# A change to a kernel

A Trainium2 kernel in raw Bass. Each change is traced through the code before it is run; then its result is given, and at the end why.

## The inputs

From the reference program:

~~~python
D_MODEL = 1024
BATCH = 1
SEQ = 512
DEPTH = 1
D_MIX = D_MODEL
D_LRU = D_MIX // 2
LRU_HEADS = 8
LRU_HEAD_DIM = D_LRU // LRU_HEADS
CONV_WIDTH = 4
LRU_C = 8.0
D_FOURIER = D_MIX - D_LRU
FOURIER_GROUPS = 4
FOURIER_GROUP_DIM = D_FOURIER // FOURIER_GROUPS
D_IN_PROJ = 2 * D_LRU + D_FOURIER
N_EXPERTS = 16
CAPACITY_FACTOR = 2
D_FF_EXPERT = 2 * D_MODEL
EPS = 1e-6
CHUNK = 64
LEFT_CHUNKS = 8
BAND_CHUNKS = LEFT_CHUNKS + 1
BAND = BAND_CHUNKS * CHUNK
N_HEADS = 8
HEAD_DIM = 64
ATTN_WIDTH = N_HEADS * HEAD_DIM
MAX_REL = 128
N_REL = CHUNK + MAX_REL
ATTN_SCALE = 1.0 / math.sqrt(HEAD_DIM)
NEG_INF = -1e30
SSM_WIDTH = 512
SSM_GROUP = 16
SSM_GROUPS = SSM_WIDTH // SSM_GROUP
SSM_STATE = 64
DT_MIN = 0.001
DT_MAX = 0.1
NORM_EPS = 1e-6
IN_COLS = 4 * ATTN_WIDTH + 2 * SSM_WIDTH + 2 * D_MODEL
SPLITS = list(np.cumsum([ATTN_WIDTH, ATTN_WIDTH, ATTN_WIDTH, ATTN_WIDTH, SSM_WIDTH, SSM_WIDTH, D_MODEL])[:])
_drawn_inputs = setup_inputs
def setup_inputs(seed=0):
    out = dict(first_inputs(seed))
    for name, value in second_inputs(seed + 1).items():
        if name != "x":
            out[name + "_2"] = value
    return out
def setup_inputs(seed=0):
    import zlib
    import numpy as np
    out = dict(_drawn_inputs(seed))
    spreads = {}
    factors = {'norm1_g': 3.136,
     'conv_b': 2.914,
     'lru_ba_f': 8.0,
     'lru_bx_f': 8.0,
     'lru_ba_b': 8.0,
     'lru_bx_b': 8.0,
     'norm2_g': 3.665,
     'normf_g': 2.712,
     'norm_gain_2': 8.0,
     'rel_bias_2': 8.0,
     'ssm_a_re_2': 64.0,
     'ssm_a_im_2': 64.0,
     'ssm_log_dt_2': 64.0,
     'ssm_b_re_2': 64.0,
     'ssm_b_im_2': 64.0,
     'ssm_c_re_2': 64.0,
     'ssm_c_im_2': 64.0,
     'b_glu_2': 53.947,
     'gate_bias_2': 40.359,
     'final_gain_2': 7.792}
    for name, (base, spread) in spreads.items():
        noise = np.random.default_rng([zlib.crc32(name.encode()), seed]).standard_normal(out[name].shape)
        drawn = base * np.exp(spread * noise) if base else spread * noise
        out[name] = __import__('jax').numpy.asarray(drawn.astype(out[name].dtype))
    for name, factor in factors.items():
        out[name] = (out[name] * factor).astype(out[name].dtype)
    return out
~~~

## The kernel

This version passes the check below. Parts that the changes do not touch are left out, as marked.

~~~python
from contextlib import ExitStack
import numpy as np
import concourse.bass as bass
from concourse import mybir
f32, f32r = mybir.dt.float32, mybir.dt.float32r
ALU = mybir.AluOpType
ACT = mybir.ActivationFunctionType
AX = mybir.AxisListType.X
P = 128
S = 512
D = 1024
TT = S // P
KT = D // P
# ... lines 14 to 41 left out
UNIT = 2048
RING = 12
RING2 = 3
B1_UNITS = 12
WIDE = 2 * UNIT
E_UNITS = 12
WIDE_RING = RING // 2
EARLY = 3
MOE_RING = WIDE_RING + EARLY
LENT, EXTRA = 5, 10
TURN = 3
FIRST = (0, 1, 3, 2, 4, 5)
# ... lines 54 to 57 left out
MOE_END = B1_UNITS + NE * E_UNITS
COLS = [("g1", KT), ("g2", KT), ("gb2", KT), ("conv_w", CONV * CT), ("conv_b", CT),
# ... lines 60 to 71 left out
class Jobs:
    def __init__(self, bank_full, unit_used):
        self.bank_full, self.unit_used = bank_full, unit_used
        self.uses, self.told, self.of, self.turn = [0] * 8, [0] * 8, {}, 0
    def add(self, name, bank=None, unit=None):
        if bank is None:
            bank = self.turn
            self.turn = (self.turn + 1) % 8
        if unit is None:
            self.told[bank] += 1
            end = (self.bank_full[bank], self.told[bank])
        else:
            end = (self.unit_used, unit + 1)
        self.of[name] = (bank, self.uses[bank], end)
        self.uses[bank] += 1
# ... lines 87 to 92 left out
def build(nc, x, cols_d, cst_d, wbd_d, w_in, dft_s, w_out, w_gate, w_up, w_down, gf_d, w_in2, relp,
          bc_d, w_glu, w_ao, w_so, w_out2, gfin_d, out, u_dram, y_dram, x_dram, l_dram):
    with ExitStack() as ctx:
# ... lines 96 to 111 left out
        ring = [area(f"ring{s}", s * UNIT, UNIT) for s in range(RING)]
        ring_r = [area_r(f"ring{s}_r", s * UNIT, UNIT) for s in range(RING)]
        wide = [area(f"wide{s}", s * WIDE, WIDE) for s in range(WIDE_RING)]
        xres = area("xres", RING * UNIT, TT, D)
# ... lines 116 to 120 left out
        hT_lo2 = area_r("hT_lo2", RING * UNIT, KT, S)
        extra = area("extra", ends["xres"], WIDE)
# ... lines 123 to 138 left out
        hi_b1 = ring_r[4:6] + [area_r(f"hi{i}", ends["conv"] + i * UNIT, UNIT) for i in range(2)]
        mix_hi = [hT_hi[:, g, :] for g in range(CT)] + [area_r(f"mix_hi{g}", 3 * UNIT + g * S, S) for g in range(CT)]
# ... lines 141 to 169 left out
        slot_x2 = area("slot_x2", 11 * UNIT, 512)
        chosenT = area_r("chosenT", ends["gsel"], S)
        slot_hi, slot_lo = (area_r(n, ends["th"] + i * 512, 512) for i, n in enumerate(("slot_hi", "slot_lo")))
        lent = area("lent", ends["xinT"], WIDE)
        assert ends["lent"] == ends["eo"]
        first_rows = area("first_rows", ends["gsel"], 512)
        early = [area(f"early{EARLY - 1}", ends["nrm"], WIDE)]
        early += [area(f"early{i}", ends["eo"] + i * WIDE, WIDE) for i in range(EARLY - 1)]
        xT = [area("xT_a", ends["mixT"], KT // 2, S), area("xT_b", ends["gt"], KT // 2, S)]
        qT = area("qT", 0 * UNIT, CT, S)
        kT = area("kT", 1 * UNIT, CT, S)
        v_s = area("v_s", 2 * UNIT, TT, LRU)
        zaT = area("zaT", 3 * UNIT, CT, S)
        zsT = area("zsT", 11 * UNIT, CT, S)
        gaT = area("gaT", 6 * UNIT, KT, S)
        assert ends["gaT"] <= RING * UNIT
        hi_b2 = [ring_r[s] for s in B2_HI]
        att_a = area("att_a", ends["xres"], 10 * P)
        att_b = area("att_b", ends["att_a"], 6 * P)
        att_c = area("att_c", 8 * UNIT, 4 * P)
        pT_b = area("pT_b", ends["att_c"], 10 * P)
        assert ends["pT_b"] <= 9 * UNIT
# ... lines 192 to 215 left out
        gfb = area("gfb", ends[f"early{EARLY - 2}"], D)
        prep = area("prep", ends["wext"], 24, GP)
        prot = area("prot", ends["prep"], 2, GP, NCH // 2)
        assert ends["gsT"] <= ends["toep"] and ends["prot"] <= ends["toep"]
        za_hi = area_r("za_hi", ends["pT"], CT, S)
        y_hi = area_r("y_hi", ends["za_hi"], CT, S)
        ga_hi = area_r("ga_hi", ends["pT"], KT, S)
        ys_hi = area_r("ys_hi", ends["bbd"], CT, S)
        za_lo, y_lo, ys_lo, ga_lo = (area_r(f"{n}_lo", ends[n] - w * S, w, S)
                                     for n, w in (("zaT", CT), ("qT", CT), ("kT", CT), ("gaT", KT)))
        assert ends["ga_hi"] <= ends["bbd"]
        yT = qT
        ysT = kT
        pTs = (pT, pT_b)
        ATT = [[(att_a, 0), (att_a, P), (att_a, 3 * P), (att_a, 6 * P)],
               [(att_c, 3 * P), (att_b, 4 * P), (att_c, 0), (att_b, 0)]]
        def att_tile(h, q):
            v, at = ATT[h % 2][q]
            return v[:, at:at + (q + 1) * P]
        bank = [ctx.enter_context(nc.psum_tensor(f"bank{b}", [P, 512], f32)) for b in range(8)]
        def sem(name):
            return ctx.enter_context(nc.semaphore(name))
# ... lines 238 to 243 stand in the diff
        x_saved, x_back = sem("x_saved"), sem("x_back")
        bank_full = [sem(f"bank_full{b}") for b in range(8)]
        bank_read = [sem(f"bank_read{b}") for b in range(8)]
        x_in = [sem(f"x_in{t}") for t in range(TT)]
        cols_in, cst_in, gf_in, rel_in = sem("cols_in"), sem("cst_in"), sem("gf_in"), sem("rel_in")
        bc_in, gfin_in = sem("bc_in"), sem("gfin_in")
        dve_step, act_step, pool_step = sem("dve_step"), sem("act_step"), sem("pool_step")
        square_sum, root_mean, normed = sem("square_sum"), sem("root_mean"), sem("normed")
        folded = sem("folded")
        pad_zero, halves, lam_ln, k_ready = (
            sem("pad_zero"), sem("halves"), sem("lam_ln"), sem("k_ready"))
        swap_in, decay_ready, gate_squared = sem("swap_in"), sem("decay_ready"), sem("gate_squared")
        conv_ready, acts_ready, m2_ready, root_ready, lru_done = (
            sem("conv_ready"), sem("acts_ready"), sem("m2_ready"), sem("root_ready"), sem("lru_done"))
        gelu_in, gelu_tanh, gt_free = sem("gelu_in"), sem("gelu_tanh"), sem("gt_free")
        soft_in, aff_ready, pos_ready = (
            sem("soft_in"), sem("aff_ready"), sem("pos_ready"))
        nearly, sel_ready, gsel_ready, tanh_ready, act_ready = (
            sem("nearly"), sem("sel_ready"), sem("gsel_ready"), sem("tanh_ready"), sem("act_ready"))
        u_out, u_in, y_out, y_in = sem("u_out"), sem("u_in"), sem("y_out"), sem("y_in")
        l_out, toep_in = sem("l_out"), sem("toep_in")
        prep_in, prep_exp, prep_sin, sin_arg = (
            sem("prep_in"), sem("prep_exp"), sem("prep_sin"), sem("sin_arg"))
        wext_ready, wc_ready, pw_ready, states_ready = (
            sem("wext_ready"), sem("wc_ready"), sem("pw_ready"), sem("states_ready"))
        bbd_ready, ygelu_in, ytanh, y_ready = (
            sem("bbd_ready"), sem("ygelu_in"), sem("ytanh"), sem("y_ready"))
        max_ready, exp_ready, prob_ready = sem("max_ready"), sem("exp_ready"), sem("prob_ready")
        th_ready, glu_ready, merged = sem("th_ready"), sem("glu_ready"), sem("merged")
        between, final_ready, stored = sem("between"), sem("final_ready"), sem("stored")
        x_sums, gained, gained_sums = sem("x_sums"), sem("gained"), sem("gained_sums")
        x_root = sem("x_root")
        gf_half_in, pairs_ready, slot_sums, slot_gained = (
            sem("gf_half_in"), sem("pairs_ready"), sem("slot_sums"), sem("slot_gained"))
        slot_root, slot_high, slot_low, slot_x2_ready, slot_x2_out = (
            sem("slot_root"), sem("slot_high"), sem("slot_low"), sem("slot_x2_ready"), sem("slot_x2_out"))
        down_rows = [sem(f"down_rows{i}") for i in range(2)]
        jobs = Jobs(bank_full, unit_used)
# ... lines 282 to 286 left out
        W_LRU, W_DFT = 5, 6
        jobs.turn = 0
        in_units = (0, 1, 2, 3, 4, 7)
        for what, n in order_b1:
            if what == "in":
                jobs.add(f"in{n}", unit=in_units[n // 2] if n % 2 else None)
            elif what == "four":
                for half in range(2):
                    jobs.add(f"four{n}_{half}")
            elif what == "lru":
                for i in range(4):
                    jobs.add(f"lru{n}_{i}", unit=W_LRU if (n, i) == (CT - 1, 3) else None)
            elif what == "mid":
# ... lines 300 to 302 left out
                jobs.add(f"cos{n}", unit=W_DFT if n == CT - 1 else None)
        for o in range(8):
            jobs.add(f"out{o}", unit=B1_UNITS - 1 if o == 7 else None)
        for t in range(TT):
            for h in range(2):
                jobs.add(f"xb{t}_{h}", jobs.bank(f"out{2 * t + h}"))
        jobs.add("logitT", jobs.bank("out0"))
        jobs.add("logits", jobs.bank("out1"))
        jobs.add("scoreT", 2)
        jobs.add("posT", 3)
        jobs.uses[0] += 2
        jobs.told[0] += 2
        moe_uses, moe_told = list(jobs.uses), list(jobs.told)
        EU = [3, 3, 2, 1, 1, 2, 2, 2]
        EF = [3, 2, 1, 1, 1, 2, 2, 1]
        SCATTER = (1, 2, 3, 4, 5, 6, 7, 0)
        LU = [0, 2, 1, 0, 0, 1, 3, 0]
        LF = [0, 1, 0, 0, 0, 1, 3, 1]
        LAST = NE - 1
        for b in range(8):
            jobs.uses[b] += LAST * EU[b] + LU[b]
            jobs.told[b] += LAST * EF[b] + LF[b]
        for k in range(KT):
# ... lines 326 to 337 stand in the diff
        SCORE_AT = {t: (b, sum((q + 1) * P for _, q in tiles[:n])) for b, tiles in enumerate(SCORE_TILES)
                    for n, t in enumerate(tiles)}
        for b in range(6):
            jobs.add(f"score0_{b}", b if b < 5 else 7)
        for n, name in enumerate(("st_re", "st_im")):
            jobs.add(f"{name}_0", 5 + n)
        for i in range(STEPS):
            odd, (one, other) = i % 2, ((6, 7), (7, 6))[i // 2 % 2]
            if i == HEADS:
                jobs.turn = 5
            for n in range(2):
                jobs.add(f"gate{2 * i + n}", ((5, one), (other, 5))[odd][n] if i < HEADS else None, M + 8 + i if n else None)
            if odd and i < HEADS:
                p = i // 2
                for a, b, at in ((0, 0, 0), (1, 0, 3), (0, 1, 1), (1, 1, 4), (0, 2, 2), (1, 2, other)):
                    jobs.add(f"probT{2 * p + a}_{b}", at)
                jobs.add(f"lags_{p}", one)
                jobs.add(f"pv{p}", other)
                if p + 1 < PAIRS:
                    for b in range(6):
                        jobs.add(f"score{p + 1}_{b}", b if b < 5 else one)
            if not odd and i <= HEADS:
                c = i // 2
# ... lines 361 to 379 left out
        def slot_of(unit):
            return unit % RING if unit < MOE_END else B2_SLOTS[unit - MOE_END]
        moe_ring = [wide[s] for s in FIRST] + early
        def place(n):
            return n - (n > LENT) - (n > EXTRA)
        before_in_ring = {place(n): n for n in range(4 * E_UNITS) if n not in (LENT, EXTRA)}
        last_of = {s: B1_UNITS + max(n for n in range(E_UNITS, NE * E_UNITS) if place(n) % MOE_RING == i)
                   for i, s in enumerate(FIRST)}
        loads_b1 = [sum(u % RING == s for u in range(B1_UNITS)) for s in range(RING)]
        def loaded(eng, unit):
            s = slot_of(unit)
# ... lines 391 to 395 left out
        def view(unit, inner):
            return ring[slot_of(unit)].rearrange("p (k n) -> p k n", n=inner)
        split_units = [*in_units[:5], W_DFT, in_units[5], *range(8, B1_UNITS), *range(M, M + 30)]
        split_tiles = [f"{n}{k}" for n, w in (("xT", KT), ("four", 2), ("mix", CT), ("lru", CT), ("yT", KT), ("za", CT), ("y", CT),
                                              ("ys", CT), ("ga", KT)) for k in (Y_ORDER if n == "yT" else range(w))]
        split_tiles = [h for t in split_tiles for h in ([t + "_0", t + "_1"] if t[:4] == "four" else [t])]
        split_tiles.insert(split_tiles.index("mix0"), "mid")
        in_sbuf = [t for t in split_tiles if t not in jobs.of]
        def hi_of(unit):
            if unit >= M:
                return hi_b2[(unit - M) % 2]
            if unit in in_units:
                return ring_r[RING - 2 + in_units.index(unit) % 2]
            return hi_dft if unit == W_DFT else hi_b1[unit - 8]
        def high_stands(eng, tile):
            eng.wait_ge(hi_ready, split_tiles.index(tile) + 1)
        def both_stand(eng, tile):
            if tile in jobs.of:
                was_read(eng, tile)
            else:
                eng.wait_ge(lo_ready, in_sbuf.index(tile) + 1)
# ... lines 417 to 420 left out
        def both(unit, inner):
            return view_r(hi_of(unit), inner), view_r(ring_r[slot_of(unit)], inner)
# ... lines 423 to 432 left out
        def _(sp):
            def load(unit, src, inner):
                s = slot_of(unit)
                if unit >= MOE_END:
                    v = unit - MOE_END
                    past = [k for k in range(v) if B2_SLOTS[k] == s]
                    last = MOE_END + past[-1] if past else last_of[s // 2]
                    sp.wait_ge(unit_used, last + 1)
                    if v == SLOT8_BACK:
                        sp.wait_ge(*jobs.end(f"pv{PAIRS - 1}"))
                elif unit >= RING:
                    sp.wait_ge(unit_used, unit - RING + 1)
                sp.dma_start(view(unit, inner), src).then_inc(ring_full[s], 16)
            for t in range(TT):
                sp.dma_start(xres[:, t, :], x[t * P:(t + 1) * P, :]).then_inc(x_in[t], 16)
            w_in_k = w_in.rearrange("(k p) n -> p k n", p=P)
            for i, c in enumerate((0, 1, 4, 5, 2, 3)):
                load(in_units[i], w_in_k[:, :, 256 * c:256 * c + 256], 256)
                if i == 1:
                    load(W_LRU, wbd_d.rearrange("p (k n) -> p k n", n=P), P)
            sp.dma_start(ring[W_DFT][:, 0:NDFT], dft_s).then_inc(ring_full[W_DFT], 16)
            w_out_m = w_out.rearrange("(m p) n -> p m n", p=P)
            for u, m in enumerate((4, 6, 0, 2)):
                if u >= 2:
# ... lines 457 to 462 stand in the diff
                    src = w[bass.ds(e, 1), 2 * j * P:(2 * j + 2) * P, :].rearrange("a (p i) n -> p (a i n)", i=2)
                else:
                    j = m - KT
                    src = w_down[bass.ds(e, 1), 4 * j * P:(4 * j + 4) * P, :].rearrange("a (p i) n -> p (a i n)", i=4)
                    if parts:
                        sp.dma_start(dst[:, 0:2 * D], src[:, 0:2 * D]).then_inc(down_rows[0], 16)
                        sp.dma_start(dst[:, 2 * D:3 * D], src[:, 2 * D:3 * D]).then_inc(down_rows[1], 16)
                        dst, src = dst[:, 3 * D:], src[:, 3 * D:]
# ... lines 471 to 477 stand in the diff
                    sp.wait_ge(*jobs.end("posT"))
                    load_expert(0, n, lent, lent_full)
                else:
                    if q < WIDE_RING:
                        sp.wait_ge(unit_used, (6, 9, 9, 7, 9, B1_UNITS - 1)[FIRST[q]] + 1)
                    elif q == WIDE_RING:
# ... lines 484 to 497 stand in the diff
                            sp.wait_ge(unit_used, i * (TURN * E_UNITS) + (B1_UNITS + n - MOE_RING + 1))
                        load_expert(i * TURN + (r + 1), m, moe_ring[q % MOE_RING], moe_full[q % MOE_RING],
                                    final and (r, m) == (TURN - 1, E_UNITS - 1))
            load_turn(0, first=True)
            with sp.Fori(1, NE // TURN - 1) as i:
                load_turn(i)
            load_turn(NE // TURN - 1, final=True)
            w2 = w_in2.rearrange("(k p) n -> p k n", p=P)
            order = [8, 9, 0, 1, 2, 3, 4, 5, 6, 7, 10, 11] + list(range(12, 20))
            for u, c in enumerate(order):
                load(MOE_END + u, w2[:, :, 256 * c:256 * c + 256], 256)
                if u == RING2 - 1:
                    for t in range(TT):
                        sp.wait_ge(between, t + 1)
                        sp.dma_start(x_dram[t * P:(t + 1) * P, :], added[:, t, :]).then_inc(x_saved, 16)
            sp.wait_ge(x_saved, 16 * TT)
            sp.wait_ge(slot_x2_out, 16)
            sp.wait_ge(*jobs.end(f"pv{PAIRS - 1}"))
            sp.dma_start(added, x_dram.rearrange("(t p) n -> p t n", p=P)).then_inc(x_back, 16)
            k_ao, k_glu, k_so = (w.rearrange("(k p) n -> p k n", p=P) for w in (w_ao, w_glu, w_so))
            for u, (k_w, c) in enumerate(((k_ao, 0), (k_glu, 512), (k_glu, 0), (k_ao, 512), (k_so, 0), (k_so, 512))):
                load(MOE_END + 20 + u, k_w[:, :, c:c + 512], 512)
            for i in range(4):
                load(MOE_END + 26 + i, w_out2.rearrange("(m p) n -> p m n", p=P)[:, 2 * i:2 * i + 2, :], D)
            for o in range(2 * TT):
                t, h = o // 2, slice(o % 2 * 512, o % 2 * 512 + 512)
                sp.wait_ge(final_ready, o + 1)
                sp.dma_start(out[t * P:(t + 1) * P, h], added[:, t, h]).then_inc(stored, 16)
            sp.wait_ge(stored, 16 * 2 * TT)
        @block.tensor
        def _(pe):
# ... lines 529 to 547 left out
            def split(unit):
                pe.wait_ge(w_lo, split_units.index(unit) + 1)
            def product(dst, a, b, first, last):
                pe.matmul(dst, a[0], b[1], start=first, stop=False)
                pe.matmul(dst, a[1], b[0], start=False, stop=False)
                return pe.matmul(dst, a[0], b[0], start=False, stop=last)
# ... lines 554 to 564 left out
            def top_first(unit, names, tiles, low, order):
                w_top, w_rest = both(unit, 256)
                pe.wait_ge(w_hi, split_units.index(unit) + 1)
# ... lines 568 to 604 left out
            def out_project(prefix, rows, unit0, ms, rows_ready, router=False):
                for u, m0 in enumerate(ms):
# ... lines 607 to 622 left out
                    if not tail:
                        last.then_inc(unit_used, 1)
            pe.wait_ge(cst_in, 16)
            transposes("xT", 0, nrm)
            for what, n in order_b1:
# ... lines 628 to 630 left out
                elif what == "in":
# ... lines 632 to 635 left out
                elif what == "four":
# ... lines 637 to 645 left out
                elif what == "mid":
# ... lines 647 to 651 left out
                elif what == "lru":
# ... lines 653 to 657 left out
                    for d in range(2):
                        one, two = start(f"lru{n}_{2 * d}"), start(f"lru{n}_{2 * d + 1}")
                        for a in range(2):
                            here, there = slice(64 * a, 64 * a + 64), slice(64 - 64 * a, 128 - 64 * a)
                            first = pe.matmul(one[here, :], wbd[here, 8 * d + n, here], conv[here, n, :],
# ... lines 663 to 665 left out
                        finish(f"lru{n}_{2 * d}", first)
                        finish(f"lru{n}_{2 * d + 1}", second)
                else:
# ... lines 669 to 674 left out
                    w = [v[:, 0:NDFT].rearrange("p (k n) -> p k n", n=HW) for v in (hi_dft, ring_r[W_DFT])]
# ... lines 676 to 713 left out
            def other_rows(*ks):
                for t in range(TT):
                    pe.wait_ge(normed, 2 * TT + t + 1)
                for k in ks:
                    b = start(f"yT{k}")
                    for t in range(TT):
                        pe.matmul(b[:, t * P:(t + 1) * P], turned_rows[:, t, k * P:(k + 1) * P], ident,
                                  is_transpose=True, start=(t == 0), stop=False)
            def gathered_transposes(rows=xg):
                for j in range(4):
                    last = pe.transpose(bank[0][:, j * P:(j + 1) * P],
                                        rows[:, 2 * P * (j // 2) + j % 2:2 * P * (j // 2 + 1):2], ident)
                last.then_inc(bank_full[0], 1)
            def expert(e, turn, r, final=False):
                first = turn is None
                def bank_free(b, n):
                    pe.wait_ge(bank_read[b], e * EU[b] + (moe_uses[b] + n))
                def arrived(m):
                    if first and m == EXTRA:
                        pe.wait_ge(extra_full, 16)
                        return extra
                    if first and m == LENT:
# ... lines 736 to 741 stand in the diff
                bank_free(0, 0 if first else -1)
                for b in range(1, 5):
                    bank_free(b, 0)
                for m in range(KT):
                    w = arrived(m).rearrange("p (i n) -> p i n", i=2)
                    for i in range(2):
                        k = 2 * (m // 2) + i
                        for q in range(4):
# ... lines 750 to 755 stand in the diff
                        bank_free(6, 0)
                        for t in range(TT):
                            last = pe.matmul(bank[6][:, 0:2], gsel[:, t, :, :].rearrange("p a b -> p (a b)"), aff[:, t, LAST:NE + 1],
                                             start=(t == 0), stop=(t == TT - 1))
                        last.then_inc(bank_full[6], 1)
                    if final and m == 3:
                        for b in (5, 6, 7, 0):
                            bank_free(b, 0)
                        gather(added, 7)
                    if final and m == 6:
                        other_rows(0)
                if not final:
                    pe.wait_ge(sel_ready, e + 2)
                    bank_free(0, 0)
                    gather()
                for b in range(2):
                    pe.wait_ge(act_ready, 2 * e + (b + 1))
                    bank_free(5 + b, b if final else 0)
                    for q in range(4):
                        last = pe.transpose(bank[5 + b][:, q * P:(q + 1) * P], act[:, b, q:4 * P:4], ident)
                    last.then_inc(bank_full[5 + b], 1)
                pe.wait_ge(gsel_ready, e + 1)
# ... lines 778 to 784 left out
                for j in range(4):
                    parts = final and j == 3
                    if not parts:
                        w = arrived(KT + j).rearrange("p (i n) -> p i n", i=4)
                    for i in range(4):
                        at = 64 * (j % 2)
                        if parts and i == 0:
                            pe.wait_ge(down_rows[0], 16)
                            w = moe_ring[place((r + 1) * E_UNITS + KT + j) % MOE_RING].rearrange("p (i n) -> p i n", i=4)
                        elif parts and i == 2:
                            pe.wait_ge(down_rows[1], 16)
                        elif parts and i == 3:
                            arrived(KT + j)
# ... lines 798 to 801 left out
                    last.then_inc(unit_used, 1)
                    if final and j == 0:
                        other_rows(5)
                if final:
# ... lines 806 to 813 left out
                    other_rows(3, 4)
                    other_rows(6)
                    for slots, ready, done in ((slot_hi, slot_high, False), (slot_lo, slot_low, True)):
                        pe.wait_ge(ready, 1)
                        for k in Y_ORDER:
                            n, c = 64 * (k // 4), (k % 4) * P
                            last = pe.matmul(bank[k][:, :], slots[n:n + 64, c:c + P], chosenT[n:n + 64, :],
                                             start=False, stop=done)
                            if done:
                                finish(f"yT{k}", last)
                    return
                bank_free(0, 1)
                gathered_transposes()
                bank_free(1, 2)
                bank_free(7, 1)
                for o, b in enumerate(SCATTER):
                    t, n = o // 2, o % 2
                    bank_free(b, EU[b] - 1)
                    pe.matmul(bank[b][:, :], gselT[64 * n:64 * n + 64, t, :], eo[64 * n:64 * n + 64, :],
                              start=True, stop=True).then_inc(bank_full[b], 1)
            pe.wait_ge(sel_ready, 1)
            pe.wait_ge(bank_read[0], moe_uses[0] - 2)
            gather()
# ... lines 837 to 842 stand in the diff
                    expert(i * TURN + (r + 1), i, r)
            for r in range(TURN):
                expert(TURNS * TURN + (r + 1), TURNS, r, r == TURN - 1)
            h_both = (hT_hi, hT_lo2)
            top_first(M, ("proj0", "proj1"), "yT", hT_lo2, Y_ORDER)
            for n in range(2, 12):
                unit = M + n // 2
                if n % 2 == 0:
                    split(unit)
                project(f"proj{n}", both(unit, 256), (n % 2) * P, h_both, KT)
            for u in range(2):
                split(M + 6 + u)
                w = both(M + 6 + u, 256)
                for t in range(TT):
                    b = start(f"v{u}_{t}")
                    for k in range(KT):
                        last = product(b[:, 0:256], [v[:, k, t * P:(t + 1) * P] for v in h_both],
                                       [v[:, k, :] for v in w], k == 0, k == KT - 1)
                    finish(f"v{u}_{t}", last)
            for n in range(4, 12):
                was_read(pe, f"proj{n}")
            for u in range(2):
                for t in range(TT):
# ... lines 866 to 968 left out
        def _(act_e):
# ... lines 970 to 976 left out
            def squares(n0, first=None):
                for t in range(TT):
                    if first is not None:
                        first(t)
# ... lines 981 to 986 left out
            def copy_out(name, dst, src=None):
                full(act_e, name)
                read(name, act_e.activation(dst, bank[jobs.bank(name)][:, :] if src is None else src, ACT.Copy))
            def weights_hi(unit):
                loaded(act_e, unit)
                if unit in (8, 9):
                    act_e.wait_ge(unit_used, unit - 3)
                elif unit == 10:
                    act_e.wait_ge(gt_free, CT)
                elif unit in in_units[2:]:
                    act_e.wait_ge(unit_used, in_units[in_units.index(unit) - 2] + 1)
                elif unit in (M, M + 1):
                    s = B2_HI[unit - M]
                    act_e.wait_ge(unit_used, last_of[s // 2] + 1)
                elif unit > M:
                    act_e.wait_ge(unit_used, unit - 1)
                act_e.activation(hi_of(unit), used(unit, ring[slot_of(unit)]), ACT.Copy).then_inc(w_hi, 1)
            def tile_hi(dst, src, **kw):
                act_e.activation(dst, src, ACT.Copy, **kw).then_inc(hi_ready, 1)
# ... lines 1006 to 1121 left out
            def expert(e, final=False):
# ... lines 1123 to 1137 left out
                act_e.wait_ge(unit_used, e * E_UNITS + (B1_UNITS + KT - 1))
# ... lines 1139 to 1149 left out
                if not final:
                    act_e.wait_ge(unit_used, e * E_UNITS + (B1_UNITS + E_UNITS))
# ... lines 1152 to 1161 left out
            scaled_hi("yT", "gb2", Y_ORDER)
# ... lines 1163 to 1171 left out
            def staged(c):
                name = f"proj{c}"
# ... lines 1174 to 1176 left out
            for n in range(12):
# ... lines 1178 to 1181 left out
                else:
                    copy_out(f"proj{n}", (qT if n < 8 else kT)[:, n % 4, :])
# ... lines 1184 to 1192 left out
            for i in range(STEPS):
# ... lines 1194 to 1200 left out
                for n in range(2):
                    name, g = f"gate{2 * i + n}", 2 * i + n
                    full(act_e, name)
                    src = bank[jobs.bank(name)][:, :]
                    if g < 2 * CT:
                        dst = (zaT if g < CT else zsT)[:, g % CT, :]
                        if g == CT:
                            act_e.wait_ge(slot_x2_out, 16)
                        act_e.activation(dst, src, ACT.Tanh, scale=0.5).then_inc(th_ready, 1)
                    else:
                        j = g - 2 * CT
                        dst = (gaT if j < KT else gsT)[:, j % KT, :]
                        if j == KT:
                            full(act_e, f"ssm{CT - 1}")
                        read(name, act_e.activation(dst, src, ACT.Tanh, scale=0.5, bias=hbias[:, 24 + j:25 + j]))
# ... lines 1216 to 1233 left out
                if i in (GELU_STEP, GELU_STEP + 1):
# ... lines 1235 to 1238 left out
                    for c in cs:
                        act_e.wait_ge(y_ready, c + 1)
                        tile_hi(y_hi[:, c, :], yT[:, c, :])
# ... lines 1242 to 1267 left out
        def _(pool):
# ... lines 1269 to 1291 left out
            pool.wait_ge(unit_used, B1_UNITS + WIDE_RING + EARLY)
# ... lines 1293 to 1316 left out
            pool.indirect_dma_start(x_dram.rearrange("t (a c) -> (t a) c", a=2),
                                    bass.IndirectOffsetOnAxis(ap=slot_row, axis=0), slot_x2, None).then_inc(slot_x2_out, 16)
            for h in range(HEADS):
                pool.dma_start(relb[:, h, :], bass.AP(tensor=relp.tensor, offset=h * (REL + P), ap=[[1, P], [1, REL]])
                               ).then_inc(rel_in, 16)
            for c in range(CT):
                was_read(pool, f"proj{c}")
# ... lines 1324 to 1328 left out
            def output_table(c):
# ... lines 1330 to 1339 left out
                for ts in (slice(0, T8), slice(T8, T8 + 1)):
# ... lines 1341 to 1348 left out
                    last = pool.tensor_tensor(wi, wi, sc, ALU.subtract)
# ... lines 1350 to 1354 left out
            for c in range(CT):
# ... lines 1356 to 1359 left out
                for t in range(T8):
                    pool.dma_start(toep[t * SG:(t + 1) * SG, :, :],
                                   bass.AP(tensor=l_dram.tensor, offset=c * P * row + t * SG,
# ... lines 1363 to 1372 left out
            pool.dma_start(yT, y_dram.rearrange("(c p) t j -> p c (t j)", p=P)).then_inc(y_in, 16)
# ... lines 1374 to 1383 left out
        def _(dve):
# ... lines 1385 to 1389 left out
            def tt(out_, a, b, op):
                return dve.tensor_tensor(out_, a, b, op)
            def stt(out_, a, s, b, op0, op1):
                return dve.scalar_tensor_tensor(out_, a, s, b, op0, op1)
            def normalise(n0, count0, dst, tiles=range(TT)):
                for t in tiles:
                    dve.wait_ge(root_mean, count0 + t + 1)
                    dve.tensor_scalar(dst[:, t, :], xres[:, t, :], stat[:, n0 + 4 + t:n0 + 5 + t], None,
                                      ALU.mult).then_inc(normed, 1)
            def weights_lo(unit):
                dve.wait_ge(w_hi, split_units.index(unit) + 1)
                tt(used(unit, ring_r[slot_of(unit)]), used(unit, ring[slot_of(unit)]), hi_of(unit),
                   ALU.subtract).then_inc(w_lo, 1)
            def tile_lo(tile, dst, src, hi):
                high_stands(dve, tile)
                tt(dst, src, hi, ALU.subtract).then_inc(lo_ready, 1)
            def scaled_lo(prefix, gain, ks, low):
                for k in ks:
                    if prefix == "xT" and k >= 3 * KT // 4:
                        full(dve, f"{prefix}{KT - 1}")
                    high_stands(dve, f"{prefix}{k}")
                    read(f"{prefix}{k}", stt(low[:, k, :], bank[k][:, :], col(gain, k), hT_hi[:, k, :], ALU.mult,
                                             ALU.subtract))
# ... lines 1413 to 1420 left out
            scaled_lo("xT", "g1", range(2), hT_lo)
            weights_lo(0)
            scaled_lo("xT", "g1", range(2, KT), hT_lo)
            weights_lo(1)
            dve.wait_ge(lam_ln, 1)
            link(dve.tensor_scalar(kpos, col("lam", 0, 2 * CT), 0.0, None, ALU.min))
            link(tt(kpos, kpos, kneg, ALU.subtract))
# ... lines 1428 to 1454 left out
            def folds():
# ... lines 1456 to 1461 left out
                tt(f[:, :, 1:HALF], f[:, :, 1:HALF], f[:, :, S - 1:HALF:-1], ALU.subtract).then_inc(folded, 1)
            def unfold(g):
# ... lines 1464 to 1466 left out
                tt(y[:, 0:HB], b[:, 0:HB], sin_part[:, g, :], ALU.subtract)
# ... lines 1468 to 1481 left out
            weights_lo(2)
            convolved(2)
            weights_lo(3)
# ... lines 1485 to 1487 left out
            weights_lo(4)
# ... lines 1489 to 1491 left out
            weights_lo(W_DFT)
            weights_lo(7)
            recurrence_inputs(2)
            for c in range(2):
                for part in range(2):
                    name = f"four{c}_{part}"
                    high_stands(dve, name)
                    read(name, tt(flat(four_lo[:, c, part, :, :]), bank[jobs.bank(name)][:, :],
                                  flat(four_hi[:, c, part, :, :]), ALU.subtract))
            high_stands(dve, "mid")
            read("mid", tt(flat(mid_lo[0:1, :, :]), bank[jobs.bank("mid")][0:1, :], flat(mid_hi[0:1, :, :]), ALU.subtract))
            recurrence_scans(2)
            weights_lo(8)
# ... lines 1505 to 1511 left out
            weights_lo(9)
            recurrence_scans(3)
            gelu_cubes()
            weights_lo(10)
# ... lines 1516 to 1525 left out
            weights_lo(11)
# ... lines 1527 to 1571 left out
            def select(e):
                return tt(sel, posT[:, :, bass.ds(e, 1)].to_broadcast([P, TT, CAP]),
                          slotrow.unsqueeze(1).to_broadcast([P, TT, CAP]), ALU.is_equal)
            def gated(e):
                return tt(gsel, sel.unsqueeze(2).to_broadcast([P, TT, 2, CAP]),
                          aff[:, :, bass.ds(e, 1)].unsqueeze(3).to_broadcast([P, TT, 2, CAP]), ALU.mult)
# ... lines 1578 to 1589 left out
            def slot_products(e, factor=0.5):
# ... lines 1591 to 1593 left out
                dve.wait_ge(unit_used, e * E_UNITS + (B1_UNITS + KT))
# ... lines 1595 to 1597 left out
            def expert(e, plain=False, first=False):
# ... lines 1599 to 1613 left out
                for o, b in enumerate(SCATTER):
# ... lines 1615 to 1617 left out
                    if first:
# ... lines 1619 to 1637 left out
                dve.tensor_scalar(r, r, stat[:, 36 + t:37 + t], stat[:, 40 + t:41 + t], ALU.mult, ALU.mult).then_inc(normed, 1)
            last_full(7, 0)
            for t in range(TT):
                dve.wait_ge(x_root, t + 1)
                stt(added[:, t, :], added[:, t, :], stat[:, 28 + t:29 + t], gfb, ALU.mult, ALU.mult).then_inc(between, 1)
            dve.wait_ge(gsel_ready, NE)
            for n in range(2):
                last = tt(paired[:, 64 * n:64 * n + 64], ident[:, 0:64], ident[:, 64:128], ALU.add)
            last.then_inc(pairs_ready, 1)
            last_full(6, 0)
            dve.tensor_scalar(stat[:, 46:47], bank[6][:, 0:1], 0.5, None, ALU.mult)
            tt(slot_row, bank[6][:, 1:2], col("half"), ALU.add).then_inc(bank_read[6], 1)
            dve.wait_ge(bank_read[6], LAST * EU[6] + moe_uses[6] + 1)
            slot_products(LAST, stat[:, 46:47])
            dve.wait_ge(gf_half_in, 32)
            dve.wait_ge(unit_used, MOE_END)
            tt(th[:, 0, :], bank[7][:, :], gf_half, ALU.mult).then_inc(slot_gained, 1)
            dve.wait_ge(slot_gained, 1)
            dve.scalar_tensor_tensor(th[:, 1, :], th[:, 0, :], 1.0 / D, th[:, 0, :], ALU.mult, ALU.mult,
                                     accum_out=stat[:, 45:46]).then_inc(slot_gained, 1)
            last_full(6, 2)
            link(dve.tensor_scalar(stat[:, 48:49], bank[6][:, 0:1], EPS, None, ALU.add))
            stt(stat[:, 49:50], stat[:, 48:49], EPS, bank[6][:, 1:2], ALU.mult, ALU.add).then_inc(bank_read[6], 1)
# ... lines 1661 to 1668 stand in the diff
            def p(n):
                return prep[:, n, :]
            def cmul(dst, a, b, s):
                tt(s[0], a[0], b[0], ALU.mult)
                tt(s[1], a[1], b[1], ALU.mult)
                tt(s[2], a[0], b[1], ALU.mult)
                link(tt(s[3], a[1], b[0], ALU.mult))
                tt(dst[0], s[0], s[1], ALU.subtract)
                link(tt(dst[1], s[2], s[3], ALU.add))
            dve.wait_ge(between, TT)
            dve.memset(flat(prep), 0.0).then_inc(prep_in, 1)
            dve.wait_ge(prep_exp, 1)
            tt(p(1), col("a_re", 0, GP), p(0), ALU.mult)
            link(tt(p(2), col("a_im", 0, GP), p(0), ALU.mult))
            link(dve.tensor_scalar(p(5), p(2), 1 / TWO_PI, ROUND, ALU.mult, ALU.add))
            dve.tensor_scalar(p(5), p(5), -ROUND, None, ALU.add).then_inc(prep_in, 1)
            dve.wait_ge(prep_in, 2)
            link(stt(p(8), p(5), -PI_HI, p(2), ALU.mult, ALU.add))
            link(stt(p(8), p(5), -PI_MID, p(8), ALU.mult, ALU.add))
            link(stt(p(5), p(5), -PI_LO, p(8), ALU.mult, ALU.add))
            dve.tensor_scalar(p(5), p(5), -3.1415925, 3.1415925, ALU.max, ALU.min).then_inc(sin_arg, 1)
            dve.wait_ge(prep_exp, 3)
            dve.wait_ge(prep_sin, 2)
# ... lines 1692 to 1707 left out
            link(tt(p(15), p(15), p(16), ALU.subtract))
# ... lines 1709 to 1711 left out
            weights_lo(M + 2)
# ... lines 1713 to 1724 left out
            weights_lo(M + 3)
# ... lines 1726 to 1729 left out
            weights_lo(M + 4)
# ... lines 1731 to 1735 left out
            while n < NCH:
# ... lines 1737 to 1742 left out
                link(tt(rotc[:, :, hi], s0, s1, ALU.subtract))
# ... lines 1744 to 1747 left out
                if n == NCH // 2:
                    weights_lo(M + 5)
# ... lines 1750 to 1756 left out
            def input_table(c):
# ... lines 1758 to 1766 left out
                link(tt(wr, wr, s, ALU.subtract))
# ... lines 1768 to 1770 left out
            def states(c):
# ... lines 1772 to 1785 left out
                link(tt(t2, t2, t3, ALU.subtract))
# ... lines 1787 to 1793 left out
                for a in range(2):
                    q = slice(64 * a, 64 * a + 64)
                    last = tt(hbd[q, 0, :, a, 1:NCH], t0[q, :, 0:NCH - 1], t2[q, :, 0:NCH - 1], ALU.subtract)
# ... lines 1797 to 1812 left out
            weights_lo(M + 6)
            input_table(0)
            weights_lo(M + 7)
            weights_lo(M + 8)
            dve.wait_ge(rel_in, 16 * HEADS)
            link(dve.memset(relb[0:CHUNK, :, 0:CHUNK], -1e30))
            def gelu_end(c):
                dve.wait_ge(ytanh, c + 1)
                stt(yT[:, c, :], tmp[:, c % 2, :], 1.0, yT[:, c, :], ALU.add, ALU.mult).then_inc(y_ready, 1)
                dve.wait_ge(y_ready, c + 1)
            def scores_out(p, a):
                h = 2 * p + a
                for q in range(TT):
                    b, at = SCORE_AT[a, q]
                    name, nk, dst = f"score{p}_{b}", (q + 1) * P, att_tile(a, q)
                    full(dve, name)
                    src = bank[jobs.bank(name)][:, at:at + nk]
                    near = min(nk, REL)
                    if nk > near:
                        dve.tensor_scalar(dst[:, 0:nk - near], src[:, 0:nk - near], SCALE, col("rb_far", h),
                                          ALU.mult, ALU.add)
                    moved = stt(dst[:, nk - near:nk], src[:, nk - near:nk], SCALE,
# ... lines 1835 to 1840 left out
                    dve.tensor_reduce(top_of(a, q), dst, AX, ALU.max, negate=True).then_inc(max_ready, 1)
# ... lines 1842 to 1847 left out
            for i in range(STEPS):
# ... lines 1849 to 1861 left out
                weights_lo(M + 9 + i)
# ... lines 1863 to 1865 left out
                for n in range(2):
                    g = 2 * i + n
                    if g < 2 * CT:
                        name = f"gate{g}"
                        dst = (zaT if g < CT else zsT)[:, g % CT, :]
                        dve.wait_ge(th_ready, g + 1)
                        read(name, stt(dst, dst, 1.0, bank[jobs.bank(name)][:, :], ALU.add, ALU.mult))
# ... lines 1873 to 1878 left out
                if i in (GELU_STEP, GELU_STEP + 1):
                    cs = range(2 * (i - GELU_STEP), 2 * (i - GELU_STEP) + 2)
                    for c in cs:
                        y, s = yT[:, c, :], tmp[:, c % 2, :]
# ... lines 1883 to 1888 left out
                    for c in cs:
                        tile_lo(f"y{c}", y_lo[:, c, :], yT[:, c, :], y_hi[:, c, :])
# ... lines 1891 to 1895 left out
            weights_lo(M + 21)
            for d in range(4):
                attention_out(d)
            weights_lo(M + 22)
            weights_lo(M + 23)
# ... lines 1901 to 1913 left out
            weights_lo(M + 24)
            for d in range(4, KT):
                attention_out(d)
            weights_lo(M + 25)
            for d in range(KT):
                if d == 4:
                    weights_lo(M + 26)
# ... lines 1921 to 1930 left out
            for u in range(27, 30):
                weights_lo(M + u)
# ... lines 1933 to 1950 left out
def lay_out(i):
# ... lines 1952 to 1962 left out
    parts = {
        "g1": tiles(f["norm1_g"]), "g2": tiles(f["norm2_g"]), "gb2": tiles(f["norm_gain_2"][0]),
# ... lines 1965 to 1992 left out
    return {
        "x": f["x"][0], "cols": cols, "cst": cst, "wbd": bd.reshape(P, -1), "w_in": f["w_in"], "dft_s": dft_s,
        "w_out": f["w_out"], "w_gate": f["w_gate"], "w_up": f["w_up"], "w_down": f["w_down"],
# ... lines 1996 to 2017 left out
~~~

## The check

Each version is built for the chip and then run in the instruction-level simulator with its race detector on. The run must end, and the outputs must be finite and agree with the reference within bounds. A version can fail by a data race, a semaphore race, a deadlock, NaN or inf, wrong values, a read of memory that it has not written, or a refusal by the build. The simulator fills memory that was never written with NaN and refuses most reads of bytes that still belong to an earlier tile. The race detector takes semaphore waits and drains, with what follows from them, as order. Queue order serves between TensorE's matmuls and transposes, except in the row-tile case below; on another engine it does not order a compute instruction's write after an earlier compute instruction's read, whatever the distance. It also counts as data races, when nothing orders them, two engines on one PSUM bank and 32-partition quadrant, reads included; two matmuls from different row tiles of one tiling mode into one bank and quadrant; and two Pool instructions in which different Q7 cores both read or both write the same 16 partitions, the cores being counted from each operand's start partition. A wait on an engine's compute instruction covers its earlier compute instructions. Most reads of SBUF or PSUM bytes last written under another tensor's name are refused, padding included.

## Change 1, to the kernel above

~~~diff
--- before.py
+++ after.py
@@ -238,6 +238,8 @@
         ring_full = [sem(f"ring_full{s}") for s in range(RING)]
         moe_full = [sem(f"moe_full{s}") for s in range(MOE_RING)]
         extra_full, lent_full = sem("extra_full"), sem("lent_full")
+        half_used = [sem(f"half_used{i}") for i in range(2)]
+        half_full = [sem(f"half_full{i}") for i in range(2)]
         unit_used = sem("unit_used")
         w_hi, w_lo = sem("w_hi"), sem("w_lo")
         hi_ready, lo_ready = sem("hi_ready"), sem("lo_ready")
@@ -326,12 +328,11 @@
             jobs.add(f"yT{k}", k)
         Y_ORDER = (0, 4, 1, 5, 2, 6, 3, 7)
         M = MOE_END
-        jobs.turn = 0
         for n in range(12):
-            jobs.add(f"proj{n}", unit=M + n // 2 if n % 2 else None)
+            jobs.add(f"proj{n}", Y_ORDER[n % 8], unit=M + n // 2 if n % 2 else None)
         for u in range(2):
             for t in range(TT):
-                jobs.add(f"v{u}_{t}", unit=M + 6 + u if t == TT - 1 else None)
+                jobs.add(f"v{u}_{t}", Y_ORDER[(4 + TT * u + t) % 8], unit=M + 6 + u if t == TT - 1 else None)
         GELU_STEP = 2 * CT + 2
         STEPS = 12
         SCORE_TILES = [((0, 3),), ((1, 3),), ((0, 2), (0, 0)), ((1, 2), (1, 0)), ((0, 1),), ((1, 1),)]
@@ -457,6 +458,17 @@
                     sp.wait_ge(unit_used, in_units[2 + u] + 1)
                 load(8 + u, w_out_m[:, m:m + 2, :], D)
             sp.wait_ge(unit_used, 8)
+            def load_halves(e, m, dst, arrived, i):
+                if m < KT:
+                    w, j = (w_gate, w_up)[m % 2], m // 2
+                    src = w[bass.ds(e, 1), 2 * j * P:(2 * j + 2) * P, :].rearrange("a (p i) n -> p (a i n)", i=2)
+                else:
+                    j = m - KT
+                    src = w_down[bass.ds(e, 1), 4 * j * P:(4 * j + 4) * P, :].rearrange("a (p i) n -> p (a i n)", i=4)
+                sp.wait_ge(half_used[i], 1)
+                sp.dma_start(dst[:, 0:UNIT], src[:, 0:UNIT]).then_inc(half_full[i], 16)
+                sp.wait_ge(unit_used, B1_UNITS + i + 1)
+                sp.dma_start(dst[:, UNIT:WIDE], src[:, UNIT:WIDE]).then_inc(arrived, 16)
             def load_expert(e, m, dst, arrived, parts=False):
                 if m < KT:
                     w, j = (w_gate, w_up)[m % 2], m // 2
@@ -471,7 +483,9 @@
                 sp.dma_start(dst, src).then_inc(arrived, 16)
             for n in [n for n in range(E_UNITS - 1) if n not in (LENT, EXTRA)] + [EXTRA, LENT, E_UNITS - 1]:
                 q = place(n)
-                if n == EXTRA:
+                if q == MOE_RING:
+                    load_halves(0, n, moe_ring[0], moe_full[0], 0)
+                elif n == EXTRA:
                     sp.wait_ge(square_sum, 2 * TT)
                     load_expert(0, n, extra, extra_full)
                 elif n == LENT:
@@ -484,14 +498,15 @@
                         sp.wait_ge(unit_used, B1_UNITS)
                     elif q == WIDE_RING + 1:
                         sp.wait_ge(*jobs.end("logitT"))
-                    elif q >= MOE_RING:
-                        sp.wait_ge(unit_used, B1_UNITS + before_in_ring[q - MOE_RING] + 1)
                     load_expert(0, n, moe_ring[q % MOE_RING], moe_full[q % MOE_RING])
             def load_turn(i, first=False, final=False):
                 for r in range(TURN):
                     for m in range(E_UNITS):
                         n = (r + 1) * E_UNITS + m
                         q = place(n)
+                        if first and q == MOE_RING + 1:
+                            load_halves(r + 1, m, moe_ring[1], moe_full[1], 1)
+                            continue
                         if first:
                             sp.wait_ge(unit_used, B1_UNITS + before_in_ring[q - MOE_RING] + 1)
                         else:
@@ -736,6 +751,8 @@
                         pe.wait_ge(lent_full, 16)
                         return lent
                     n = place(m if first else (r + 1) * E_UNITS + m)
+                    if first and n == MOE_RING:
+                        pe.wait_ge(half_full[0], 16)
                     loads = 16 * (n // MOE_RING + 1)
                     pe.wait_ge(moe_full[n % MOE_RING], loads if first else turn * (16 * TURN * E_UNITS // MOE_RING) + loads)
                     return moe_ring[n % MOE_RING]
@@ -750,6 +767,8 @@
                             o = 64 * (q % 2)
                             last = pe.matmul(bank[1 + 2 * (m % 2) + q // 2][o:o + 64, :], xinT[:, k, :],
                                              w[:, i, q * 512:(q + 1) * 512], start=(k == 0), stop=(k == KT - 1))
+                        if first and m < 2 and i == 0:
+                            last.then_inc(half_used[m], 1)
                     last.then_inc(unit_used, 1)
                     if final and m == 2:
                         pe.wait_ge(gsel_ready, e + 1)
@@ -837,6 +856,7 @@
             pe.wait_ge(bank_read[0], moe_uses[0] - 1)
             gathered_transposes(first_rows)
             expert(0, None, 0)
+            pe.wait_ge(half_full[1], 16)
             TURNS = NE // TURN - 1
             with pe.Fori(0, TURNS) as i:
                 for r in range(TURN):
@@ -1661,8 +1681,13 @@
             dve.wait_ge(slot_high, 1)
             dve.wait_ge(slot_gained, 1)
             stt(slot_lo, th[:, 0, :], stat[:, 50:51], slot_hi, ALU.mult, ALU.subtract).then_inc(slot_low, 1)
-            weights_lo(M)
-            scaled_lo("yT", "gb2", Y_ORDER, hT_lo2)
+            dve.wait_ge(w_hi, split_units.index(M) + 1)
+            halves_of = [tuple(v[:, i * UNIT // 2:(i + 1) * UNIT // 2] for v in (ring_r[slot_of(M)], ring[slot_of(M)], hi_of(M)))
+                         for i in range(2)]
+            tt(*halves_of[0], ALU.subtract)
+            scaled_lo("yT", "gb2", Y_ORDER[:2], hT_lo2)
+            tt(*halves_of[1], ALU.subtract).then_inc(w_lo, 1)
+            scaled_lo("yT", "gb2", Y_ORDER[2:], hT_lo2)
             dve.wait_ge(slot_root, 2)
             dve.tensor_scalar(slot_x2, th[:, 0, :], stat[:, 51:52], None, ALU.mult).then_inc(slot_x2_ready, 1)
             weights_lo(M + 1)
~~~

### Trace

1. The diff, hunk by hunk.
   - (a) It adds semaphores `half_used[0..1]` and `half_full[0..1]`.
   - (b) `proj*` and `v*` jobs get explicit PSUM banks from `Y_ORDER`, and `jobs.turn = 0` goes.
   - (c) New `load_halves` issues two DMAs into one wide slot.
   - (d) The first-expert loop tests `q == MOE_RING` first, and its old `elif q >= MOE_RING` wait goes.
   - (e) `load_turn` sends q = MOE_RING + 1 to `load_halves` with slot 1.
   - (f) `arrived` adds a wait on `half_full[0]`.
   - (g) The matmuls increment `half_used[m]` after i = 0 for m < 2.
   - (h) PE waits on `half_full[1]` after `expert(0, None, 0)`.
   - (i) DVE subtracts unit M's low part in two halves around two `scaled_lo` tiles.

2. Banks, (b). proj0..7 take 0, 4, 1, 5, 2, 6, 3, 7, and proj8..11 take 0, 4, 1, 5. v0_0..3 use indices 4..7, so banks 2, 6, 3, 7; v1_0..3 use indices 0..3, so 0, 4, 1, 5. `add` still counts `uses[bank]` in program order, and `was_read` and `start` work from those counts. proj0 and proj1 need yT0 and yT4 read, and these are the first two tiles in `Y_ORDER`. Does the dropped turn reset reach a later job? The printed gates use explicit banks until `if i == HEADS: jobs.turn = 5`. Lines 361 to 379 are left out and may use the turn, but bookkeeping is by count, so nothing printed breaks.

3. DVE halves, (i). `weights_lo(M)` becomes a wait on the same `w_hi` count, half 0, the scaled tiles yT0 and yT4, then half 1 with `then_inc(w_lo, 1)`. The increment comes after both halves, and a wait on it covers the earlier DVE instructions. The two halves touch disjoint columns (0..1023 and 1024..2047). Can DVE stall PE in a cycle? `scaled_lo` needs `hi_ready` for yT0 and yT4, which ACT gives once `finish("yT...")` has run, before `top_first`. No cycle appears in the printed lines.

4. Half release, (g). For the first expert, m = 0, i = 0, the four q matmuls read `w[:, 0, :]`, columns 0..2047, exactly `dst[:, 0:UNIT]`. The increment sits on the q = 3 matmul, and matmuls complete in program order by the Trainium skill's TensorE page. The second half waits for `unit_used >= B1_UNITS + i + 1`, 13 for slot 0 and 14 for slot 1, reached when that whole unit is done. The release of the original contents is sound for both slots.

5. Which n take the new branch in (d)? `place(n)` is `n - (n > LENT) - (n > EXTRA)` with LENT 5 and EXTRA 10. The order is 0, 1, 2, 3, 4, 6, 7, 8, 9, then 10, 5, 11. The q values are 0..4, then 5, 6, 7, 8 for 6..9. For n = 10: 10 - 1 - 0 = 9. For n = 5: 5. For n = 11: 11 - 1 - 1 = 9. MOE_RING is 6 + 3 = 9. Both n = 10 and n = 11 therefore satisfy `if q == MOE_RING:`, and this test stands ahead of `elif n == EXTRA`. The extra unit was meant to be caught by the name test first; here it never reaches it.

6. Following n = 10. `load_halves(0, 10, moe_ring[0], moe_full[0], 0)` waits `half_used[0] >= 1`, loads the first half with `half_full[0]` += 16, waits `unit_used >= 13`, and loads the second half with `moe_full[0]` += 16. PE reaches m = 0 of expert 0 without this unit, so SP does get through. n = 5 then waits `jobs.end("posT")`, already reached, and loads `lent`. n = 11 calls `load_halves(0, 11, moe_ring[0], ...)` with the same slot and index.

7. Are the two loads of slot 0 ordered? The n = 11 first-half DMA waits only on `half_used[0] >= 1`, met by the same single PE increment as before. The n = 11 second half waits only on `unit_used >= 13`, also already met. Between them SP waits on nothing that the n = 10 DMAs increment: neither `half_full[0]` nor `moe_full[0]`. The posT wait concerns an earlier PE job. The Trainium skill's DMA page says two DMAs through one queue are not ordered and only the completion semaphore orders them. Two DMAs write the same 128 x 2048 words of `moe_ring[0]` with nothing between: a write-write race on every schedule.

8. Does PE order them indirectly? PE's only waits on those counts are in `arrived`. At m = 11 it waits `half_full[0] >= 16` and `moe_full[0] >= 32`; both come after m = 10, and SP does not wait for PE there. Moreover `moe_full[0]` would rise to 48, so 32 could be met without unit 11.

9. The other consequence is at PE's m = 10 (KT + j with j = 2). `if first and m == EXTRA: pe.wait_ge(extra_full, 16)`. The only printed increment of `extra_full` is `load_expert(0, n, extra, extra_full)`, now unreachable. PE would stop there for ever, and SP would later stop on `unit_used` counts beyond it. This comes after PE has worked through m = 5..9, later than SP's issue of n = 11, since unit 5 itself is loaded just before n = 11.

10. Remaining places. For (e), n = 12 gives q = 10 = MOE_RING + 1 and slot 1 once only; n = 13 gives 11. `half_used[1]` and `unit_used >= 14` release it. The wait (h) on `half_full[1]` precedes the first read of unit 12, whose `moe_full[1]` wait covers the second half. This part closes.

11. Weighing. Two certain faults share one cause, the branch order with `place(10) == place(11) == 9`. The overlapping DMAs into `moe_ring[0]` are issued first; the wait on `extra_full` that nothing satisfies is met later by PE. The forecast is a data race on `moe_ring[0]`, with a hang as the alternative if the stop is reported before the race.

Verdict before the run: it fails with a data race (chance of passing: 2 in 100).

### Result

The version failed with a data race.

~~~text
RaceCondition: Single-core race (core 0)
WRITE(wide0_73) without proper synchronization with prior op WRITE(wide0_73) that updates half_full0 to 16, but this WRITE only waited on half_full0 >= 0. Both are SDMA packets (numbered per (queue, engine) ring, over the whole run, in the order their producers registered them): prior is packets on HWDGE queue of SP (qSPDynamicHW) engines 0,1,2,3,4,5,6,7,8,9,10,11,12,13,14,15 (#25 on engine 0); current is packets on HWDGE queue of SP (qSPDynamicHW) engines 0,1,2,3,4,5,6,7,8,9,10,11,12,13,14,15 (#28 on engine 0): same ring (engine 0), but no packet from #25 up to (not including) #28 carries DMB [cut]
Prior Instruction I-226 :  SP DMACopy wait:S[half_used0]>=1 out=[dt.float32@wide0_73_set:[[4096, 128], [1, 2048]]] in=[dt.float32@in_w_down_set+1048576:[[4096, 128], [1, 2048]]] queue=qSPDynamicHW mode=Copy oob_is_err=True cce_op=AluOpType.bypass single_packet=False ant_dge_precooked=True  update:S[half_full0]+=16
Current Instruction I-232 :  SP DMACopy wait:S[half_used0]>=1 out=[dt.float32@wide0_73_set:[[4096, 128], [1, 2048]]] in=[dt.float32@in_w_down_set+1572864:[[4096, 128], [1, 2048]]] queue=qSPDynamicHW mode=Copy oob_is_err=True cce_op=AluOpType.bypass single_packet=False ant_dge_precooked=True  update:S[half_full0]+=16
~~~

## Trying a fix

Steps 5 to 7 found it. I-226 is unit 10's first half, source offset 1048576 in `w_down`; I-232 is unit 11's, offset 1572864. Both write `wide0` after only `half_used0 >= 1`. The repair tests `n == EXTRA` first, which also restores the load of `extra`.

~~~diff
--- before.py
+++ after.py
@@ -484,9 +484,9 @@
             for n in [n for n in range(E_UNITS - 1) if n not in (LENT, EXTRA)] + [EXTRA, LENT, E_UNITS - 1]:
                 q = place(n)
-                if q == MOE_RING:
-                    load_halves(0, n, moe_ring[0], moe_full[0], 0)
-                elif n == EXTRA:
+                if n == EXTRA:
                     sp.wait_ge(square_sum, 2 * TT)
                     load_expert(0, n, extra, extra_full)
+                elif q == MOE_RING:
+                    load_halves(0, n, moe_ring[0], moe_full[0], 0)
                 elif n == LENT:
                     sp.wait_ge(*jobs.end("posT"))
~~~

Unit 10 goes to `extra`, so `extra_full` reaches 16. Only unit 11 is halved into slot 0: `half_full[0]` ends at 16 and `moe_full[0]` at 32, as `arrived` expects. Slot 1 serves only unit 12, and later reloads follow PE's waits for both halves. The patch brings no new count. The remaining risk is a hidden fault in the new banks, where left-out jobs may depend on `jobs.turn`, or in the split subtraction. Chance of passing: 86 in 100.

The patched version passed the check.

The pass confirms that testing `n == EXTRA` first leaves one halved load into `moe_ring[0]` and lets PE past `extra_full`; it was not run on a chip. This cures the fault and gives up nothing of the change. The forecast has two slips: "Slot 1 serves only unit 12", yet `moe_ring[1]` also takes unit 1 and later reloads, and `moe_full[0]` does not end at 32: it stands there for expert 0's unit 11 and rises with the later reloads of `moe_ring[0]`. The bank and subtraction hunks were not tested alone.

## Why change 1 failed

A slot whose index comes from `place` has one owner per index only among the units that the ring holds; unit 10 is exempt and must be kept from a test of that index alone. Before the change `if n == EXTRA:` did so, and unit 11 was the only one to meet the `q >= MOE_RING` wait.

A chip would be harmed too: the Trainium skill's DMA page leaves two writes through one queue unordered without the completion semaphore. By the printed lines PE would not get as far as reading those bytes at unit 11, since it stops on `extra_full` at unit 10, so the chip would hang.

The trace in hindsight. The forecast was right. Step 5 decided it, by computing `place` for both n = 10 and n = 11 and comparing the order of the tests; step 7 followed the two DMAs to the missing wait. The hang of step 9 and the early count of step 8 were not reached by a run; by the code the patched version has neither, since `extra` is loaded again. Step 2 left the later use of the turn counter to left-out lines, and step 3 rested on printed lines only; the pass of the patched version, which keeps those edits, is consistent with both in the simulator.

To carry over. When a slot-index test is put ahead of a name test in a chain of branches, compute the index for every item, the specially placed ones included, because an item exempt from the ring can share an index with one inside it. Then check that each DMA into a reused slot is ordered, directly or through other waits, after the completion of the previous DMA that wrote the same bytes and after their last read.
